# A change to a kernel

A Trainium2 kernel in raw Bass. Each change is traced through the code before it is run; then its result is given, and at the end why.

## The inputs

From the reference program:

~~~python
D_MODEL = 1024
BATCH = 1
SEQ = 256
DEPTH = 1
HEAD_DIM = 64
N_HEADS_A = D_MODEL // (2 * HEAD_DIM)
N_HEADS_B = D_MODEL // (2 * HEAD_DIM)
WIDTH_A = N_HEADS_A * HEAD_DIM
WIDTH_B = N_HEADS_B * HEAD_DIM
MIX_WIDTH = WIDTH_A + WIDTH_B
N_IDX_HEADS = 8
IDX_DIM = 64
TOPK_MAX = 256
D_FF = 2816
N_BUCKETS = 32
MAX_DISTANCE = 128
SPARSE_BLOCK = 32
SB_BLOCK = 128
N_SUBLAYERS = 3
N_MOD = 3 * N_SUBLAYERS
EPS = 1e-6
IN_SIZES = [WIDTH_A, WIDTH_A, WIDTH_A, N_IDX_HEADS * IDX_DIM, IDX_DIM, N_IDX_HEADS,
            WIDTH_B, WIDTH_B, WIDTH_B]
IN_COLS = sum(IN_SIZES)
IN_SPLITS = list(np.cumsum(IN_SIZES)[:-1])
FOURIER_GROUPS = 4
FOURIER_WIDTH = D_MODEL // 2
FOURIER_GROUP_DIM = FOURIER_WIDTH // FOURIER_GROUPS
MLA_HEADS = 8
QK_NOPE_DIM = 64
QK_ROPE_DIM = 32
V_HEAD_DIM = (D_MODEL // 2) // MLA_HEADS
Q_LORA_RANK = 384
KV_LORA_RANK = 256
Q_BLOCK = 128
ROPE_THETA = 10000.0
NORM_EPS = 1e-6
N_ADA = 9
SPLIT_1 = FOURIER_WIDTH
SPLIT_2 = SPLIT_1 + Q_LORA_RANK
def setup_inputs(seed=0):
    out = dict(first_inputs(seed))
    for name, value in second_inputs(seed + 1).items():
        if name != "x":
            out[name + "_2"] = value
    return out
def setup_inputs(seed=0):
    import zlib
    import numpy as np
    out = dict(_drawn_inputs(seed))
    spreads = {}
    factors = {'g_out_a': 5.218,
     'g_out_b': 5.179,
     'ada_b_2': 4.914,
     'ffn1_norm_2': 8.0,
     'mix_norm_2': 8.0,
     'q_norm_2': 8.0,
     'w_q_up_2': 8.0,
     'kv_norm_2': 8.0,
     'w_kv_up_2': 3.713,
     'w_mla_out_2': 3.765,
     'ffn2_norm_2': 55.033,
     'final_norm_2': 8.753}
    for name, (base, spread) in spreads.items():
        noise = np.random.default_rng([zlib.crc32(name.encode()), seed]).standard_normal(out[name].shape)
        drawn = base * np.exp(spread * noise) if base else spread * noise
        out[name] = __import__('jax').numpy.asarray(drawn.astype(out[name].dtype))
    for name, factor in factors.items():
        out[name] = (out[name] * factor).astype(out[name].dtype)
    return out
~~~

## The kernel

This version passes the check below. Parts that the changes do not touch are left out, as marked.

~~~python
from contextlib import ExitStack
import concourse.bass as bass
from concourse import mybir
F32 = mybir.dt.float32
F32R = mybir.dt.float32r
I32 = mybir.dt.int32
ALU = mybir.AluOpType
ACT = mybir.ActivationFunctionType
AX = mybir.AxisListType
P = 128
D = 1024
S = 256
T = S // P
KD = D // P
F = 2816
FC = 256
NC = F // FC
NB = 512
PIECE = 2048
H = 8
# ... lines 21 to 32 left out
SLOT_A, SLOT_B, SLOT_D, SLOT_E = 0, 1, 2, 3
# ... lines 34 to 36 left out
QL, KVL = 384, 256
def program(nc, a, out):
    ctx = ExitStack()
    with ctx:
        def sb(name, shape, dt=F32):
            return ctx.enter_context(nc.sbuf_tensor(name, shape, dt))
        def sem(name):
            return ctx.enter_context(nc.semaphore(name))
        x_res = sb("x_res", [P, T, D])
        y_row = sb("y_row", [P, T, D])
        nT = sb("nT", [P, KD, S])
        nT_hi = sb("nT_hi", [P, KD, S], F32R)
        nT_lo = sb("nT_lo", [P, KD, S], F32R)
        w_raw = sb("w_raw", [P, 3, PIECE])
# ... lines 51 to 56 left out
        gate = sb("gate", [P, 2, D])
# ... lines 58 to 66 left out
        vec_col = sb("vec_col", [P, 2, P])
        mod_col = sb("mod_col", [P, 6, 2, KD])
        c_in = sb("c_in", [P, 2, KD])
        c_act = sb("c_act", [P, 2, KD])
# ... lines 71 to 78 left out
        ps = ctx.enter_context(nc.psum_tensor("ps", [P, 8, NB], F32))
        toe_dram = nc.dram_tensor("toe_scratch", [P * 3 * P * H], F32, kind="Internal").ap()
        gate_dram = nc.dram_tensor("gate_scratch", [6, D], F32, kind="Internal").ap()
        def carve(at, *shape):
            n = 1
            for s in shape:
                n *= s
            assert at + n <= ARENA, (at, shape)
            v = arena[:, at:at + n]
            if len(shape) == 2:
                v = v.rearrange("p (a b) -> p a b", b=shape[1])
            if len(shape) == 3:
                v = v.rearrange("p (a b c) -> p a b c", b=shape[1], c=shape[2])
            return v
        mod_acc = carve(0, 2, ADA)
        acc_flat = carve(0, 2 * ADA)
        ada_raw = carve(2 * ADA, 2, ADA)
        last_gain = carve(4 * ADA, D)
# ... lines 97 to 102 stand in the diff
        gate_in = vec_rows[0:Q, 0, :].rearrange("p (k i q) -> p k i q", k=2, q=Q)
        gate_row = vec_rows[0:Q, 1, 0:2 * Q].rearrange("p (i q) -> p i q", q=Q)
        qkT = carve(0, 5, 4, S)
        TQI, TQB, TKB, TKA, TQA = range(5)
        v_row = carve(5120, 2, T, NB)
        z_sb = carve(7168, H, CAUSAL)
        u_sb = carve(10240, H, CAUSAL)
        e_sb = carve(13312, H, CAUSAL)
        score = carve(16384, CAUSAL)
        work = carve(16768, CAUSAL)
        relu = carve(17152, 4, CAUSAL)
        kw_row = h_act[:, :, 0:72]
        ki2 = sil[:, :, 0:P]
        kiT = h_act[:, 0, :]
        wi = stat[:, 32:48]
# ... lines 118 to 136 left out
        x_hi = w_hi[:, SLOT_D, :].rearrange("p (k n) -> p k n", n=S)
        x_lo = w_lo[:, SLOT_D, :].rearrange("p (k n) -> p k n", n=S)
        raw_loaded = [sem(f"raw_loaded{s}") for s in range(4)]
        hi_ready = [sem(f"hi_ready{s}") for s in range(4)]
        lo_ready = [sem(f"lo_ready{s}") for s in range(4)]
        w_used = [sem(f"w_used{s}") for s in range(4)]
        small_loaded = sem("small_loaded")
        rel_loaded = sem("rel_loaded")
        x_loaded = sem("x_loaded")
        const_ready = sem("const_ready")
        pool_step = sem("pool_step")
        c_loaded = sem("c_loaded")
        c_ready = sem("c_ready")
        vec_tr = sem("vec_tr")
        vec_ready = sem("vec_ready")
        toe_mm = sem("toe_mm")
        toe_sb = sem("toe_sb")
        toe_stored = sem("toe_stored")
# ... lines 155 to 161 stand in the diff
        folded = sem("folded")
        fold_mm = sem("fold_mm")
        gate_vecs = sem("gate_vecs")
        gate_small = sem("gate_small")
        gate_stored = sem("gate_stored")
        gate_loaded = [sem(f"gate_loaded{s}") for s in range(2)]
        last_loaded = sem("last_loaded")
        sq_done = sem("sq_done")
        ki_sq = sem("ki_sq")
        rms_done = sem("rms_done")
        y_ready = sem("y_ready")
        n_tr = sem("n_tr")
        n_ready = sem("n_ready")
        n_hi = sem("n_hi")
        n_lo = sem("n_lo")
# ... lines 177 to 215 left out
        FIRST_B = {"F0": SLOT_B, "F1": SLOT_B, "F2": SLOT_B, "F3": SLOT_D}
# ... lines 217 to 231 left out
        FOLDS = ["shift", "scale", "F0", "F0 late", "F1", "F2", "F2 late", "F3"]
        fold_cols = {
            "shift": [(0, 0, 0, 0)],
# ... lines 235 to 239 left out
            "F2 late": [(ADA, 1, 6, 5), (ADA + D, 1, 7, 5)],
        }
        fold_gates = {"F0": [0], "F0 late": [1], "F1": [0, 1], "F2 late": [0], "F3": [0]}
        b1, b2 = a["b_ada"][0], a["ada_b_2"][0]
        gates = {
            "F0": [(0, b1[2 * D:3 * D], 0, a["g_post"][0, 0], 0.5), (ADA, b1[5 * D:6 * D], 1, a["g_post"][0, 1], 1.0)],
            "F1": [(0, b1[8 * D:9 * D], 0, a["g_post"][0, 2], 0.5), (ADA + 2 * D, b2[2 * D:3 * D], 0, None, 0.5)],
            "F2": [(2 * D, b2[5 * D:6 * D], 1, None, 1.0)],
            "F3": [(0, b2[8 * D:9 * D], 0, None, 0.5)],
        }
        n_gates = {"F0": 0, "F1": 2, "F2": 4, "F3": 5}
        n_vecs = {"F0": 4, "F1": 7, "F2": 8, "F3": 9}
        gate_uses = {"F0": (0, 1), "M1": (1, 1), "F1": (0, 2), "F2": (0, 3), "M2": (1, 2), "F3": (0, 4)}
        def fold_bank(group):
            return 1 if group in ("shift", "scale") else (7 if group.endswith("late") else 3)
# ... lines 255 to 262 stand in the diff
        w_out = a["w_out"][0].rearrange("(k p) n -> p k n", p=P)
        w_out2 = a["w_out_2"][0].rearrange("(k p) n -> p k n", p=P)
        GROUPS1 = [("vb", 3144), ("qi", 1536), ("qb", 2120), ("kb", 2632), ("ka", 512), ("qa", 0), ("va", 1024)]
        KI = 1
        GROUPS2 = {"q": (512, QL), "kv": (896, KVL + ROPE), "uf": (0, NB), **{f"g{i}": (1184 + NB * i, NB) for i in range(4)}}
        ORDER2 = ["q 0", "q 1", "kv 0", "kv 1", "uf 0", "uf 1", "g0 0", "g0 1", "g1 0", "q_up 0", "q_up 1", "g1 1",
                  "g2 0", "g2 1", "g3 0", "fourier 0", "g3 1", "mla 0", "fourier 1", "mla 1",
                  "out 0 0", "out 0 1", "out 1 0", "out 1 1"]
        AFTER = {"F0": "M1", "M1": "F1", "F1": "F2", "F2": "M2", "M2": "F3", "F3": "end"}
        POST = {"F0": 0, "M1": 1, "F1": 2}
        RMS = [f"F0 {t}" for t in range(T)]
        for stage, after in AFTER.items():
            if stage == "M1":
                RMS += ["index keys", "M1 out b", "M1 out a"]
            if stage == "M2":
# ... lines 278 to 280 left out
        PAIRS = KD // 2
        TRB = {"F0": 0, "M1": 8, "O1": 16, "F1": 20, "F2": 28, "M2": 36, "O2": 44, "F3": 48}
        def raw(s, n=PIECE):
            return e_raw[:, 0:n] if s == SLOT_E else w_raw[:, s, 0:n]
# ... lines 285 to 295 left out
        def gate_up(f, half, c):
            first = isinstance(c, int) and c == 0
            if half:
                if first:
                    return FIRST_B[f], B0[f] if FIRST_B[f] == SLOT_B else D0[f]
                return SLOT_B, c + (B0[f] if FIRST_B[f] == SLOT_B else B0[f] - 1)
            if first:
                return SLOT_E, STAGES.index(f)
            return SLOT_A, c + (A0[f] - 1)
        def down_piece(f, c):
            if isinstance(c, int) and c == NC - 1:
                return SLOT_A, A0[f] + NC - 1
            return SLOT_D, c + (D0[f] if FIRST_B[f] == SLOT_B else D0[f] + 1)
        def piece2(name):
            i = ORDER2.index(name)
            if i == 0:
                return SLOT_E, STAGES.index("M2")
            return (SLOT_B, B0["M2"] + i // 2) if i % 2 else (SLOT_A, A0["M2"] + i // 2 - 1)
        SEQ1 = [(0, 0), (1, 0), "ki"] + [(half, g) for g in range(1, 7) for half in (1, 0)] + ["out 1 0", "out 1 1", "out 0 0", "out 0 1"]
        SLOTS1 = [SLOT_E, SLOT_B] + [(SLOT_A, SLOT_D, SLOT_B)[i % 3] for i in range(len(SEQ1) - 2)]
        def seq1(what):
            i = SEQ1.index(what)
            s = SLOTS1[i]
            base = {SLOT_A: A0["M1"], SLOT_B: B0["M1"], SLOT_D: D0["M1"], SLOT_E: STAGES.index("M1")}[s]
# ... lines 320 to 324 left out
        kv_up = SLOT_D, D0["M2"]
# ... lines 326 to 333 left out
        def x_junk(half):
            return sil[:].rearrange("p t n -> p (t n)") if half == 0 else gate[:, 0, 0:NB]
        prob4 = prob.rearrange("p a (b n) -> p (a b) n", n=NB)
        def rms_ready(e, name):
            e.wait_ge(rms_done, RMS.index(name) + 1)
# ... lines 339 to 345 left out
        def _(sp):
            def raw_free(s, use):
                wait(sp, lo_ready[s], use)
                settle(use)
            def settle(v):
                if not isinstance(v, int):
                    sp.sem_inc(sp_settled, 1)
            def load(s, use, parts):
                raw_free(s, use)
                for dst, src in parts:
                    sp.dma_start(dst, src).then_inc(raw_loaded[s], 16)
            def load_k4(s, use, src, k0, c0, n, nk=4):
                dst = raw(s, nk * n).rearrange("p (k n) -> p k n", n=n)
                m = nk // 2
                load(s, use, [(dst[:, 0:m], src[:, k0:k0 + m, c0:c0 + n]),
                              (dst[:, m:nk], src[:, k0 + m:k0 + nk, c0:c0 + n])])
            def load_gu(f, half, c):
                wg, wu, _ = ffn_w[f]
                s, use = gate_up(f, half, c)
                dst = raw(s).rearrange("p (k g n) -> p k g n", g=2, n=FC)
                raw_free(s, use)
                for g, w in enumerate((wg, wu)):
                    src = w.rearrange("(k p) n -> p k n", p=P)[:, 4 * half:4 * half + 4, bass.ds(c * FC, FC)]
                    sp.dma_start(dst[:, :, g, :], src).then_inc(raw_loaded[s], 16)
            def load_down(f, c):
                s, use = down_piece(f, c)
                src = ffn_w[f][2].rearrange("(c p) n -> p c n", p=P)
                dst = raw(s).rearrange("p (k n) -> p k n", n=D)
                raw_free(s, use)
                for j in range(2):
                    sp.dma_start(dst[:, j], src[:, bass.ds(c * 2 + j, 1), :].rearrange("p a n -> p (a n)")
                                 if not isinstance(c, int) else src[:, c * 2 + j, :]).then_inc(raw_loaded[s], 16)
            def load_ada(f, half, j):
                if half >= len(ada_steps[f]):
                    return
                w, c0, n, _ = ada_steps[f][half]
                src = w.rearrange("(p j) n -> p j n", j=KD)
                wait(sp, ada_done[half], j + n_ada[f])
                settle(j)
                sp.dma_start(ada_raw[:, half, 0:n], src[:, bass.ds(j, 1), c0:c0 + n].rearrange("p a n -> p (a n)")
                             if not isinstance(j, int) else src[:, j, c0:c0 + n]).then_inc(ada_loaded[half], 16)
            def ffn_loads(f, next_e, next_b):
                if f != "F0":
# ... lines 389 to 396 stand in the diff
                    load_ada(f, 0, c - 1)
                    load_ada(f, 1, c - 1)
                    load_gu(f, 0, c + 1)
                    load_gu(f, 1, c + 1)
                chunk(1)
                with sp.Fori(2, KD + 1) as c:
                    chunk(c)
                load_down(f, NC - 3)
                if f == "F0":
                    sp.wait_ge(vec_tr, 1)
                else:
                    sp.wait_ge(gate_small, n_gates[f])
                for i, (_, b, _, post, _) in enumerate(gates[f]):
                    sp.dma_start(gate_in[:, 0, i, :], b.rearrange("(r q) -> r q", q=Q)).then_inc(gate_vecs, 16)
                    if post is not None:
                        sp.dma_start(gate_in[:, 1, i, :], post.rearrange("(r q) -> r q", q=Q)).then_inc(gate_vecs, 16)
                load_gu(f, 0, NC - 1)
                load_gu(f, 1, NC - 1)
                load_down(f, NC - 2)
                next_e()
                load_down(f, NC - 1)
                next_b()
            sp.dma_start(c_in[:, 0, :], a["c"].rearrange("a (p j) -> (a p) j", j=KD)).then_inc(c_loaded, 16)
            sp.dma_start(c_in[:, 1, :], a["c_2"].rearrange("a (p j) -> (a p) j", j=KD)).then_inc(c_loaded, 16)
            sp.dma_start(rel_in[0:BUCKETS, :], a["rel_bias"]).then_inc(rel_loaded, 16)
# ... lines 422 to 450 stand in the diff
                .then_inc(toe_stored, 16)
            def group1(g, half):
                load_k4(*piece1(half, g), w_in, 4 * half, GROUPS1[g][1], NB)
            def load2(name):
                s, use = piece2(name)
                what, *at = name.split()
                h = int(at[0])
                if what in GROUPS2:
                    load_k4(s, use, w_in2, 4 * h, *GROUPS2[what])
                elif what == "q_up":
                    dst = raw(s, 3 * QL).rearrange("p (k n) -> p k n", n=QL)
                    src = a["w_q_up_2"][0].rearrange("(k p) n -> p k n", p=P)[:, :, h * QL:(h + 1) * QL]
                    load(s, use, [(dst[:, 0:2], src[:, 0:2]), (dst[:, 2:3], src[:, 2:3])])
                elif what == "out":
                    load_k4(s, use, w_out2, 4 * h, int(at[1]) * NB, NB)
# ... lines 466 to 469 left out
            dst = raw(ki_piece[0], KD * 72).rearrange("p (k n) -> p k n", n=72)
            load(*ki_piece, [(dst[:, 4 * j:4 * j + 4], w_in[:, 4 * j:4 * j + 4, 2048:2120]) for j in range(2)])
            for i in range(1, len(GROUPS1)):
                for half in (1, 0):
                    group1(i, half)
                if i == KI + 1:
                    sp.wait_ge(n_lo, TRB["M1"] + 2 * PAIRS)
                    pitch = H * CAUSAL
                    for h in range(H):
                        skew = bass.AP(toe_dram.tensor, toe_dram.offset + h * CAUSAL + P - 1, [[pitch - 1, P], [1, S]])
                        sp.dma_start(bias[:, h, :], skew).then_inc(bias_loaded, 16)
            for h, n in ((1, 0), (1, 1), (0, 0), (0, 1)):
                load_k4(*out1[h, n], w_out, 4 * h, n * NB, NB)
            sp.wait_ge(oa_mm, 1)
# ... lines 484 to 487 left out
            sp.wait_ge(h_done, 2 * NORM["M2"])
            sp.dma_start(dft[:], a["dft_s"].rearrange("(k p) n -> p k n", p=P)).then_inc(dft_loaded, 16)
            sp.dma_start(dftd[:], a["dft_d"].rearrange("p (k n) -> p k n", n=P)).then_inc(dft_loaded, 16)
            wkv = a["w_kv_up_2"][0].rearrange("(k p) n -> p k n", p=P)
            dst = raw(SLOT_D).rearrange("p (k n) -> p k n", n=D)
# ... lines 493 to 497 left out
            sp.wait_ge(om_mm, H)
# ... lines 499 to 501 left out
            sp.wait_ge(lo_ready[SLOT_E], len(STAGES))
            sp.dma_start(last_gain, a["final_norm_2"].rearrange("(a n) -> a n", a=1).broadcast_to([P, D]))\
                .then_inc(last_loaded, 16)
            for t in range(T):
                sp.wait_ge(y_ready, 12 + t + 1)
                sp.dma_start(out[0, t * P:(t + 1) * P, :], y_row[:, t, :]).then_inc(out_stored, 16)
            sp.wait_ge(out_stored, 16 * T)
        @block.gpsimd
        def _(pool):
# ... lines 511 to 534 left out
            def spread_gate(f, i):
# ... lines 536 to 540 left out
                pool.dma_start(gate[:, buf, :], gate_dram[n:n + 1].broadcast_to([P, D])).then_inc(gate_loaded[buf], 16)
# ... lines 542 to 546 left out
            rms("index keys", stat[:, 14:16], stat[:, 12:14], ki_sq, 1)
# ... lines 548 to 580 left out
        def _(act):
# ... lines 582 to 586 left out
            def norm_square(f, t):
                r = NORM[f]
                if r:
                    act.wait_ge(h_done, 2 * r - 1 + t)
                else:
                    act.wait_ge(x_loaded, 16 * T)
                act.activation(y_row[:, t, :], x_res[:, t, :], ACT.Square, scale=D ** -0.5, accum_out=stat[:, t:t + 1]).then_inc(sq_done, 1)
# ... lines 594 to 603 left out
            def boundary(stage, then=lambda: None):
# ... lines 605 to 607 left out
                norm_square(f, 0)
                if stage in POST:
                    output_squares(stage, 1)
                if f == "end":
                    norm_square(f, 1)
                    return
                norm_hi(f, 0, range(1))
                norm_square(f, 1)
# ... lines 616 to 618 left out
            def body(f, c, extra=None):
                i = FFN.index(f) * NC
                split_hi(*down_piece(f, c - 1))
                if isinstance(c, int) and c == 1:
                    act.wait_ge(row_tr, FFN.index(f) + 1)
# ... lines 624 to 629 left out
                split_hi(*(down_piece(f, c) if isinstance(c, int) and c == NC - 1 else gate_up(f, 0, c + 1)))
                used(act, gate_up(f, 1, c))
# ... lines 632 to 634 left out
                if not (isinstance(c, int) and c == NC - 1):
                    split_hi(*gate_up(f, 1, c + 1))
            def row_silu_out(f):
                i = FFN.index(f)
                act.wait_ge(row_mm, STAGES.index(f) + 1)
                act.activation(sil[:, 0, :], ps[:, 0, 0:FC], ACT.Silu).then_inc(row_silu, 1)
                used(act, gate_up(f, 1, 0))
                act.activation(sil[:, 1, :], ps[:, 1, 0:FC], ACT.Silu).then_inc(silu_done, 1)
            def ffn(f, next_e=None, next_b=None, n=PIECE):
                row_silu_out(f)
                split_hi(*gate_up(f, 1, 1))
# ... lines 646 to 649 left out
                act.wait_ge(h_ready, NC * (FFN.index(f) + 1))
# ... lines 651 to 654 left out
            act.activation(c_act[:], c_in[:], ACT.Silu).then_inc(c_ready, 1)
            for blk, rows in enumerate((
                [("b_ada", 72), ("g_pre", 24), ("g_out_a", 4), ("g_out_b", 4)],
                [("ada_b_2", 72), ("ffn1_norm_2", 8), ("mix_norm_2", 8), ("ffn2_norm_2", 8), ("q_norm_2", 3), ("kv_norm_2", 2)],
            )):
                at = 0
                for name, n in rows:
                    v = a[name]
                    v = v.rearrange("a b n -> (a b n)") if len(v.shape) == 3 else v.rearrange("a n -> (a n)")
                    act.dma_start(vec_rows[at:at + n, blk, :], v.rearrange("(r q) -> r q", q=P)).then_inc(small_loaded, 16)
                    at += n
            act.dma_start(gki[:], a["g_kidx"].broadcast_to([P, DH])).then_inc(small_loaded, 16)
            act.dma_start(freq[:], a["inv_freq"].broadcast_to([P, 16])).then_inc(small_loaded, 16)
            act.dma_start(pos_i[:], a["positions_2"].rearrange("a (t p) -> p (a t)", p=P), allow_slow_non_contiguous=True)\
                .then_inc(small_loaded, 16)
# ... lines 670 to 677 stand in the diff
            norm_hi("F0", 0, range(1, PAIRS))
            split_hi(*gate_up("F0", 0, 1))
            norm_hi("F0", 1, range(PAIRS))
            ffn("F0", piece1(0, 0), piece1(1, 0))
            boundary("F0")
            def transposed_group(g, i):
                used(act, piece1(0, g))
                for b in range(2):
                    copy(qkT[:, i, 2 * b:2 * b + 2, :],
                         ps[:, 2 * (g % 2) + b, :].rearrange("p (k n) -> p k n", n=S)).then_inc(grp_out, 1)
            def row_group(g, i):
                used(act, piece1(0 if g else 1, g))
                for t in range(T):
                    copy(v_row[:, i, t, :], ps[:, 2 * (g % 2) + t, :]).then_inc(grp_out, 1)
            def out_squares(half, i):
# ... lines 693 to 696 left out
            split_hi(*ki_piece, KD * 72)
# ... lines 698 to 758 left out
            split_hi(*gate_up("F1", 0, 0))
            split_hi(*gate_up("F1", 1, 0))
            boundary("M1", lambda: split_hi(*gate_up("F1", 0, 1)))
            ffn("F1", gate_up("F2", 0, 0), gate_up("F2", 1, 0))
            boundary("F1", lambda: split_hi(*gate_up("F2", 0, 1)))
# ... lines 764 to 843 left out
            for j in range(KD // 2):
# ... lines 845 to 851 left out
            split_hi(*gate_up("F3", 0, 0))
            split_hi(*gate_up("F3", 1, 0))
            boundary("M2", lambda: split_hi(*gate_up("F3", 0, 1)))
# ... lines 855 to 857 left out
        def _(dve):
# ... lines 859 to 863 left out
            def split_lo(s, use, n=PIECE):
                dve.wait_ge(hi_ready[s], use + 1)
                dve.tensor_tensor(lo(s, n), raw(s, n), hi(s, n).bitcast(F32), ALU.subtract).then_inc(lo_ready[s], 1)
            def norm_row(f, t):
                rms_ready(dve, f"{f} {t}")
                dve.tensor_scalar(y_row[:, t, :], x_res[:, t, :], stat[:, 8 + t:9 + t], None, ALU.mult).then_inc(y_ready, 1)
# ... lines 870 to 880 left out
            def fold(acc, at, dst):
                return dve.tensor_reduce(dst, acc[:, at:at + D].rearrange("p (r q) -> p r q", q=Q), AX.X, ALU.add,
                                         apply_transpose=True)
            def fold_all(group):
                f = group.split()[0]
                for half in range(len(ada_steps[f])):
                    dve.wait_ge(ada_done[half], n_ada[f] + KD)
                for i, (at, *_) in enumerate(fold_cols.get(group, [])):
                    last = fold(acc_flat, at, folds[:, i, :])
# ... lines 890 to 892 left out
            def mods_out(f):
                dve.wait_ge(fold_mm, FOLDS.index(f) + 1)
                for i, (_, blk, m, r) in enumerate(fold_cols.get(f, [])):
                    kind = 1 if m % 3 == 0 else 0
                    for a in range(P // Q):
                        rows = slice(a * Q, (a + 1) * Q)
                        last = dve.tensor_tensor(mod_col[rows, r, kind, :], ps[rows, fold_bank(f), i * Q + a:(i + 1) * Q:P // Q],
                                                 vec_col[rows, blk, KD * m:KD * m + KD], ALU.add)
                    link(last)
                    if not kind:
                        g = gain_at.get(r, (0, 72))
                        link(dve.scalar_tensor_tensor(mod_col[:, r, 0, :], mod_col[:, r, 0, :], 1.0,
                                                      vec_col[:, g[0], g[1]:g[1] + KD], ALU.add, ALU.mult))
            def gate_out(group, i):
# ... lines 907 to 909 left out
                dve.wait_ge(fold_mm, FOLDS.index(group) + 1)
# ... lines 911 to 920 left out
            def ada(f, half, j):
# ... lines 922 to 926 left out
                if isinstance(j, int):
                    dve.tensor_scalar(acc, ada_raw[:, half, 0:n], c_act[:, blk, 0:1], None, ALU.mult).then_inc(ada_done[half], 1)
                else:
                    dve.wait_ge(ada_done[half], j + n_ada[f])
                    dve.scalar_tensor_tensor(acc, ada_raw[:, half, 0:n], c_act[:, blk, bass.ds(j, 1)], acc, ALU.mult, ALU.add)\
                        .then_inc(ada_done[half], 1)
            def body(f, c, mods=False, hook=None, extra=None):
                i = FFN.index(f) * NC
                split_lo(*down_piece(f, c - 1))
# ... lines 936 to 943 left out
                if extra:
                    split_lo(*extra)
                split_lo(*(down_piece(f, c) if isinstance(c, int) and c == NC - 1 else gate_up(f, 0, c + 1)))
# ... lines 947 to 951 left out
                if not (isinstance(c, int) and c == NC - 1):
                    split_lo(*gate_up(f, 1, c + 1))
            def row_h(f):
                i = FFN.index(f)
# ... lines 956 to 960 left out
            def ffn(f, next_e=None):
                split_lo(*gate_up(f, 0, 1))
                row_h(f)
                split_lo(*gate_up(f, 1, 1))
# ... lines 965 to 967 left out
                with dve.Fori(2, KD + 1) as c:
# ... lines 969 to 971 left out
                dve.wait_ge(ht_hi, NC * (FFN.index(f) + 1))
                dve.tensor_tensor(nT_lo[:, 0:2, :], h_act[:], nT_hi[:, 0:2, :].bitcast(F32), ALU.subtract).then_inc(ht_lo, 1)
            def gated(stage, t, n):
# ... lines 975 to 981 left out
                return dve.tensor_tensor(y_row[:, t, cols], ps[:, output_at(stage, t) + n, :], gate[:, gate_uses[stage][0], cols], ALU.mult)
# ... lines 983 to 989 left out
            def boundary(stage, next_b=None):
                f = AFTER[stage]
                if next_b:
                    split_lo(*next_b)
# ... lines 994 to 1001 left out
                norm_row(f, 0)
# ... lines 1003 to 1009 left out
                norm_row(f, 1)
# ... lines 1011 to 1013 left out
                for pair in range(1, PAIRS):
                    norm_cols(f, 1, pair)
                    norm_lo(f, 1, pair - 1)
                norm_lo(f, 1, PAIRS - 1)
            def vectors():
                dve.wait_ge(vec_tr, 1)
                for b in range(2):
                    dve.tensor_copy(vec_col[:, b, 0:VECS[b]], ps[:, 7, b * P:b * P + VECS[b]]).then_inc(vec_ready, 1)
            dve.wait_ge(rel_loaded, 32)
            dve.tensor_copy(rel_bc[0:BUCKETS], rel_in[0:BUCKETS, :].rearrange("p (h o) -> p h o", o=1)
                            .broadcast_to([BUCKETS, H, P])).then_inc(rel_ready, 1)
            dve.wait_ge(const_ready, 2)
            link(dve.tensor_reduce(pick[:, 0:Q], ident[:].rearrange("p (r q) -> p q r", q=Q), AX.X, ALU.add))
            dve.tensor_copy(pick[:, Q:P].rearrange("p (r q) -> p r q", q=Q),
                            pick[:, 0:Q].rearrange("p (o q) -> p o q", o=1).broadcast_to([P, P // Q - 1, Q])).then_inc(pick_ready, 1)
# ... lines 1029 to 1066 stand in the diff
            norm_cols("F0", 0, 1)
            norm_lo("F0", 0, 0)
            norm_lo("F0", 0, 1)
            split_lo(*gate_up("F0", 1, 0))
            for pair in (2, 3):
                norm_cols("F0", 0, pair)
                norm_lo("F0", 0, pair)
            norm_cols("F0", 1, 0)
            for pair in range(1, PAIRS):
                norm_cols("F0", 1, pair)
                norm_lo("F0", 1, pair - 1)
            norm_lo("F0", 1, PAIRS - 1)
            ffn("F0", piece1(0, 0))
            boundary("F0", piece1(1, 0))
            split_lo(*ki_piece, KD * 72)
            split_lo(*piece1(1, 1))
            fold_all("F0 late")
            split_lo(*piece1(0, 1))
# ... lines 1085 to 1090 left out
            split_lo(*piece1(1, 2))
            rms_ready(dve, "index keys")
# ... lines 1093 to 1100 left out
            split_lo(*piece1(0, 2))
            split_lo(*piece1(1, 3))
# ... lines 1103 to 1113 left out
            def topk(first, last):
                for r in range(first, last):
                    for t in (1, 0):
                        cols = slice(0, S) if t else slice(S, CAUSAL)
                        src = score if r == 0 else work
                        dve.max(stat[:, 48 + 8 * t:56 + 8 * t], src[:, cols]).then_inc(top_found, 1)
                    for t in (1, 0):
                        cols = slice(0, S) if t else slice(S, CAUSAL)
                        src = score if r == 0 else work
                        dve.wait_ge(top_found, 2 * r + 2 - t)
                        dve.match_replace(out=work[:, cols], in_to_replace=stat[:, 48 + 8 * t:56 + 8 * t],
                                          in_values=src[:, cols], imm_value=DONE).then_inc(top_taken, 1)
                    dve.wait_ge(top_taken, 2 * r + 2)
            split_lo(*piece1(0, 3))
            dve.wait_ge(score_causal, 1)
            topk(0, 2)
            split_lo(*piece1(1, 4))
            topk(2, 5)
            split_lo(*piece1(0, 4))
            topk(5, TOPK // 8)
            dve.tensor_scalar(work[:], work[:], DONE, OFF, ALU.not_equal, ALU.mult).then_inc(sel_ready, 1)
            split_lo(*piece1(1, 5))
            dve.wait_ge(bias_loaded, 16 * H)
            dve.wait_ge(mask_ready, 1)
            for cols, src in ((slice(0, S), bias[:, :, :]), (slice(S, CAUSAL), bias[:, :, P:S])):
                w = work[:, cols]
                n = w.shape[1]
                link(dve.tensor_tensor(u_sb[:, :, cols], src, w.rearrange("p (o n) -> p o n", o=1).broadcast_to([P, H, n]), ALU.add))
            split_lo(*piece1(0, 5))
            dve.wait_ge(z_ln, 3)
            dve.scalar_tensor_tensor(e_sb[:], z_sb[:], 0.0, e_sb[:], ALU.max, ALU.add).then_inc(u_ready, 1)
            split_lo(*piece1(1, 6))
            split_lo(*piece1(0, 6))
# ... lines 1147 to 1151 left out
            for h in range(H):
                if h == 4:
                    split_lo(*out1[1, 0])
# ... lines 1155 to 1166 left out
            split_lo(*out1[1, 1])
# ... lines 1168 to 1199 left out
            split_lo(*out1[0, 0])
            out_half(6, 0, 2, nT)
            out_lo(0, 2, nT)
            split_lo(*out1[0, 1])
            split_lo(*gate_up("F1", 0, 0))
            split_lo(*gate_up("F1", 1, 0))
            boundary("M1")
            ffn("F1", gate_up("F2", 0, 0))
            boundary("F1", gate_up("F2", 1, 0))
# ... lines 1209 to 1211 left out
            def lo2(name):
                split_lo(*piece2(name), {"q": 4 * QL, "kv": 4 * (KVL + ROPE), "q_up": 3 * QL}.get(name.split()[0], PIECE))
# ... lines 1214 to 1232 left out
            split_lo(*kv_up)
# ... lines 1234 to 1237 left out
            for k in (3, 4, 0, 1, 2):
                src = ps[:, (6, 6, 7, 7, 5)[k], (k % 2) * S:(k % 2 + 1) * S]
                dst = nT[:, k, :] if k < 3 else h_act[:, k - 3, :]
                dve.tensor_scalar(dst, src, vec_col[:, 1, 96 + k:97 + k], None, ALU.mult).then_inc(lat_out, 1)
# ... lines 1242 to 1260 left out
            for t in range(T):
                kr = k_row[:, t, :].rearrange("p (h d) -> p h d", d=QH)
                for o, src in ((QK, k_rot), (QK + 16, k_rot2)):
                    link(dve.tensor_copy(kr[:, :, o:o + 16], src[:, t, :].rearrange("p (o r) -> p o r", o=1).broadcast_to([P, H, 16])))
# ... lines 1265 to 1366 left out
            split_lo(*gate_up("F3", 0, 0))
            split_lo(*gate_up("F3", 1, 0))
# ... lines 1369 to 1377 left out
        def _(pe):
            def mm3(o, xh, xl, wh, wl, start, stop):
                pe.matmul(o, xh, wh, start=start, stop=False, skip_group_check=True)
                pe.matmul(o, xh, wl, start=False, stop=False, skip_group_check=True)
                return pe.matmul(o, xl, wh, start=False, stop=stop, skip_group_check=True)
# ... lines 1383 to 1407 left out
            def col_group(s, half, bank, first_norm=None, first_half=0):
                for k in range(4):
                    kk = 4 * half + k
                    norm_waits(first_norm, range(T), kk)
                    for i in range(4):
                        o = ps[:, bank + i // 2, (i % 2) * S:(i % 2 + 1) * S]
                        cols = slice(k * NB + i * P, k * NB + (i + 1) * P)
                        pe.matmul(o, hi(s)[:, cols], nT_hi[:, kk, :], start=(half == first_half and k == 0 and i % 2 == 0),
                                  stop=False, skip_group_check=True)
                        pe.matmul(o, hi(s)[:, cols], nT_lo[:, kk, :], start=False, stop=False, skip_group_check=True)
                        last = pe.matmul(o, lo(s)[:, cols], nT_hi[:, kk, :], start=False,
                                         stop=(half != first_half and k == 3), skip_group_check=True)
                return last
            def gate_up_half(f, half, c):
                s, use = gate_up(f, half, c)
# ... lines 1423 to 1428 left out
            def body(f, c, mid=None, end=None):
                i = FFN.index(f) * NC
# ... lines 1431 to 1449 left out
            def last_downs(f):
                i = FFN.index(f) * NC
# ... lines 1452 to 1479 left out
            def row_transposes(f):
                pe.wait_ge(h_ready, NC * FFN.index(f) + 1)
# ... lines 1482 to 1485 left out
            def sum_folds(f):
                pe.wait_ge(folded, FOLDS.index(f) + 1)
                n = len(fold_cols.get(f, []))
                if n:
                    last = pe.matmul(ps[:, fold_bank(f), 0:n * Q], pick,
                                     folds[:, 0:n, :].rearrange("p n r -> p (n r)"), start=True, stop=True)
                for i in fold_gates.get(f, []):
                    last = pe.matmul(ps[0:Q, gate_bank(f), i * Q:(i + 1) * Q], gate_folds[:, i, :], pick[:, 0:Q], start=True, stop=True)
                last.then_inc(fold_mm, 1)
            def ffn(f):
                first_rows(f, [gate_up(f, half, 0) for half in range(2)], NB, (0, 1))
                body(f, 1, mid=lambda: row_transposes(f))
                with pe.Fori(2, NC - 2) as c:
                    body(f, c)
                body(f, NC - 2, end=lambda: sum_folds(f))
                body(f, NC - 1)
                last_downs(f)
            pe.wait_ge(const_ready, 2)
            pe.wait_ge(rel_ready, 1)
            for h in range(H):
                if h >= 4:
# ... lines 1507 to 1533 stand in the diff
            def group_free(g):
                wait(pe, grp_out, 2 * (g - 1))
            def group_half(g, half, first_norm=None):
                s, use = piece1(half, g)
                weights(s, use)
                col_group(s, half, 2 * (g % 2), first_norm, 1 if g >= KI else 0).then_inc(w_used[s], 1)
            def value_half(g, half):
                s, use = piece1(half, g)
                weights(s, use)
                row_group(s, [ps[:, 2 * (g % 2) + t, :] for t in range(T)], NB, None, 4 * half,
                          start=(half == 1), stop=(half == 0)).then_inc(w_used[s], 1)
            def head(i, h):
                return qkT[DH * (h % 2):DH * (h % 2) + DH, i, h // 2, :]
            first_rows("M1", [piece1(half, 0) for half in range(2)], NB, (0, 1))
            weights(*ki_piece)
            for k in range(KD):
                for t in range(T):
                    last = mm3(ps[:, 4 + t, 0:72], nT_hi[:, k, t * P:(t + 1) * P], nT_lo[:, k, t * P:(t + 1) * P],
                               hi(ki_piece[0])[:, k * 72:(k + 1) * 72], lo(ki_piece[0])[:, k * 72:(k + 1) * 72],
                               start=(k == 0), stop=(k == KD - 1))
            last.then_inc(w_used[ki_piece[0]], 1)
            sum_folds("F0 late")
# ... lines 1556 to 1566 left out
            for h in range(H):
# ... lines 1568 to 1571 left out
                pe.matmul(ps[:, 4 + h % 4, 0:S], q[:, P:S], k, start=True, stop=True, skip_group_check=True)
                pe.matmul(ps[:, 4 + h % 4, S:CAUSAL], q[:, 0:P], k[:, 0:P], start=True, stop=True,
                          skip_group_check=True).then_inc(idx_mm, 1)
# ... lines 1575 to 1581 left out
            for h in range(H):
# ... lines 1583 to 1587 left out
                pe.matmul(ps[:, 4 + h % 4, 0:S], k[:, 0:P], q, start=True, stop=True, skip_group_check=True)
                pe.matmul(ps[:, 4 + h % 4, S:CAUSAL], k[:, P:S], q[:, P:S], start=True, stop=True,
                          skip_group_check=True).then_inc(z_mm, 1)
# ... lines 1591 to 1595 left out
            for h in range(H):
# ... lines 1597 to 1601 left out
                pe.matmul(b[:, 0:CAUSAL], tri[:], e_sb[:, h, :], start=True, stop=False, skip_group_check=True)
                pe.matmul(b[:, P:S], ones[:], e_sb[:, h, S:CAUSAL], start=False, stop=True,
                          skip_group_check=True).then_inc(r_mm, 1)
            def logits(heads):
                for h in heads:
# ... lines 1607 to 1611 left out
                    pe.matmul(ps[:, 4 + h % 4, 0:S], q[:, P:S], k, start=True, stop=True, skip_group_check=True)
                    pe.matmul(ps[:, 4 + h % 4, S:CAUSAL], q[:, 0:P], k[:, 0:P], start=True, stop=True,
                              skip_group_check=True).then_inc(l_mm, 1)
# ... lines 1615 to 1620 left out
            for h in range(H):
                v = [v_row[:, 1, s, h * DH:(h + 1) * DH] for s in range(2)]
                o = [ps[:, 2 + t, h * DH:(h + 1) * DH] for t in range(T)]
                pe.matmul(o[0], z_sb[:, h, 0:P], v[0], start=True, stop=True, skip_group_check=True)
                pe.matmul(o[1], z_sb[:, h, P:S], v[0], start=True, stop=False, skip_group_check=True)
                last = pe.matmul(o[1], z_sb[:, h, S:CAUSAL], v[1], start=False, stop=True, skip_group_check=True)
# ... lines 1627 to 1638 left out
            def probs_times_v(h):
# ... lines 1640 to 1642 left out
                pe.matmul(o[1], e_sb[:, h, 0:P], v[0], start=True, stop=False, skip_group_check=True)
                pe.matmul(o[1], e_sb[:, h, P:S], v[1], start=False, stop=True, skip_group_check=True)
                return pe.matmul(o[0], e_sb[:, h, S:CAUSAL], v[0], start=True, stop=True, skip_group_check=True)
# ... lines 1646 to 1682 left out
            sum_folds("F2 late")
# ... lines 1684 to 1708 left out
            for t in range(T):
                for n in range(2):
                    for k in range(2):
                        last = mm3(ps[:, 4 + 2 * t + n, :], hT_hi[:, k, t * P:(t + 1) * P], hT_lo[:, k, t * P:(t + 1) * P],
                                   w_hi[:, SLOT_D, k * D + n * NB:k * D + (n + 1) * NB],
                                   w_lo[:, SLOT_D, k * D + n * NB:k * D + (n + 1) * NB], start=(k == 0), stop=(k == 1))
            last.then_inc(w_used[SLOT_D], 1)
# ... lines 1716 to 1725 left out
            for g in range(4):
                o = ps[:, 4 + g // 2, (g % 2) * S:(g % 2 + 1) * S]
                pe.matmul(o, dftd[:, 0, :], cu[:, g, 0:S], start=True, stop=False, skip_group_check=True)
                last = pe.matmul(o, dftd[:, 1, :], cu[:, g, S:2 * S], start=False, stop=True, skip_group_check=True)
# ... lines 1730 to 1733 left out
            for i in range(8):
                src = k_row if i < 4 else q_row
# ... lines 1736 to 1739 left out
                for j in range(2):
                    h = 2 * (i % 4) + j
                    for t in range(T):
                        last = pe.transpose(ps[0:QH, 4 + i % 4, j * S + t * P:j * S + (t + 1) * P],
                                            src[:, t, h * QH:(h + 1) * QH], ident[:])
# ... lines 1745 to 1749 left out
            def scores(h):
                if h >= 3:
                    pe.wait_ge(s_exp, 2 * (h - 2))
                for t in range(T):
                    last = pe.matmul(ps[:, 4 + h % 3, t * S:(t + 1) * S], qT[0:QH, h, t * P:(t + 1) * P], kT[0:QH, h, :],
                                     start=True, stop=True, skip_group_check=True)
                last.then_inc(s_mm, 1)
            def weighted(h):
                pe.wait_ge(sT_out, h + 1)
                for t in range(T):
                    for k in range(2):
                        last = pe.matmul(ps[:, 2 + t, h * DH:(h + 1) * DH], probT[:, h % 2, k * S + t * P:k * S + (t + 1) * P],
                                         kv_row[:, k, h * P + QK:(h + 1) * P], start=(k == 0), stop=(k == 1),
                                         skip_group_check=True)
# ... lines 1764 to 1868 left out
~~~

## The check

Each version is built for the chip and then run in the instruction-level simulator with its race detector on. The run must end, and the outputs must be finite and agree with the reference within bounds. A version can fail by a data race, a semaphore race, a deadlock, NaN or inf, wrong values, a read of memory that it has not written, or a refusal by the build. The simulator fills memory that was never written with NaN and refuses most reads of bytes that still belong to an earlier tile. The race detector takes semaphore waits and drains, with what follows from them, as order. Queue order serves between TensorE's matmuls and transposes, except in the row-tile case below; on another engine it does not order a compute instruction's write after an earlier compute instruction's read, whatever the distance. It also counts as data races, when nothing orders them, two engines on one PSUM bank and 32-partition quadrant, reads included; two matmuls from different row tiles of one tiling mode into one bank and quadrant; and two Pool instructions in which different Q7 cores both read or both write the same 16 partitions, the cores being counted from each operand's start partition. A wait on an engine's compute instruction covers its earlier compute instructions. Most reads of SBUF or PSUM bytes last written under another tensor's name are refused, padding included.

## Change 1, to the kernel above

~~~diff
--- before.py
+++ after.py
@@ -97,6 +97,8 @@
         e_raw = carve(4 * ADA, PIECE)
         first_acc = nT[:, 0:2 * D // S, :].rearrange("p k n -> p (k n)")
         first_raw = carve(2 * ADA, 3, 2 * D)
+        first_at = [first_raw[:, 0], first_raw[:, 1], first_raw[:, 2], w_raw[:, SLOT_D], gate[:].rearrange("p a n -> p (a n)"),
+                    w_raw[:, SLOT_A], first_raw[:, 0], first_raw[:, 1]]
         pick = carve(18688, P)
         folds = carve(18688 + P, 4, Q)
         gate_folds = vec_rows[:, 1, 2 * Q:4 * Q].rearrange("p (i q) -> p i q", q=Q)
@@ -155,7 +157,7 @@
         bias_loaded = sem("bias_loaded")
         rel_ready = sem("rel_ready")
         first_sum, shift_mm, last_row = map(sem, ["first_sum", "shift_mm", "last_row"])
-        first_loaded = [sem(f"first_loaded{s}") for s in range(3)]
+        first_loaded = [sem(f"first_loaded{i}") for i in range(KD)]
         ada_loaded = [sem(f"ada_loaded{s}") for s in range(2)]
         ada_done = [sem(f"ada_done{s}") for s in range(2)]
         pick_ready = sem("pick_ready")
@@ -255,8 +257,9 @@
         def gate_bank(group):
             return 6 if group.endswith("late") else 2
         n_ada = {"F0": 0, "F1": 8, "F2": 16, "F3": 24}
-        FIRST = [(0, 0), (0, 1), (0, 2), (0, 3), (1, 0), (1, 1), (1, 2), (1, 3)]
-        ON_PE = 2
+        FIRST = [(0, 0), (0, 1), (0, 2), (1, 0), (0, 3), (1, 1), (1, 2), (1, 3)]
+        SUMMED = [0, 1, 3, 5, 6, 7]
+        ON_PE = [2, 4]
         gain_at = {1: (0, 80), 2: (0, 88), 3: (1, 72), 4: (1, 80), 5: (1, 88)}
         w_in = a["w_in"][0].rearrange("(k p) n -> p k n", p=P)
         w_in2 = a["w_in_2"][0].rearrange("(k p) n -> p k n", p=P)
@@ -389,8 +392,8 @@
                     load_gu(f, 0, 1)
                 load_gu(f, 1, 1)
                 if f == "F0":
-                    sp.wait_ge(first_sum, KD - 2)
-                    sp.wait_ge(shift_mm, 2)
+                    sp.wait_ge(first_sum, len(SUMMED))
+                    sp.wait_ge(shift_mm, len(ON_PE))
                 wait(sp, h_done, 2 * NORM[f])
                 def chunk(c):
                     load_down(f, c - 1)
@@ -422,29 +425,27 @@
             sp.dma_start(onehot[0:BUCKETS, :], a["onehot"]).then_inc(rel_loaded, 16)
             src = w1.rearrange("(p j) n -> p j n", j=KD)
             def load_first(i):
-                if i >= 3:
-                    j = i - 3
-                    if j in (2, 3):
-                        sp.wait_ge(shift_mm, j - 1)
-                    else:
-                        sp.wait_ge(first_sum, j + 1 if j < 2 else j - 1)
+                if i >= 6:
+                    sp.wait_ge(first_sum, i - 5)
                 m, q = FIRST[i]
                 if i < KD - 1:
-                    sp.dma_start(first_raw[:, i % 3, :].rearrange("p (j n) -> p j n", n=D), src[:, 2 * q:2 * q + 2, m * D:(m + 1) * D])\
-                        .then_inc(first_loaded[i % 3], 16)
+                    sp.dma_start(first_at[i].rearrange("p (j n) -> p j n", n=D), src[:, 2 * q:2 * q + 2, m * D:(m + 1) * D])\
+                        .then_inc(first_loaded[i], 16)
                     return
                 for row in range(2):
-                    sp.dma_start(first_raw[:, i % 3, row * D:(row + 1) * D], src[:, 2 * q + row, m * D:(m + 1) * D])\
-                        .then_inc(last_row if row else first_loaded[i % 3], 16)
-            for i in range(3):
+                    sp.dma_start(first_at[i][:, row * D:(row + 1) * D], src[:, 2 * q + row, m * D:(m + 1) * D])\
+                        .then_inc(last_row if row else first_loaded[i], 16)
+            for i in range(2):
                 load_first(i)
             for t in range(T):
                 sp.dma_start(x_res[:, t, :], a["x"][0, t * P:(t + 1) * P, :]).then_inc(x_loaded, 16)
-            for i in range(3, KD - 1):
+            for i in range(2, 4):
                 load_first(i)
             load_gu("F0", 0, 0)
-            load_first(KD - 1)
+            for i in range(4, KD):
+                load_first(i)
             load_gu("F0", 1, 0)
+            sp.wait_ge(first_sum, SUMMED.index(5) + 1)
             load_gu("F0", 0, 1)
             sp.wait_ge(toe_sb, H)
             sp.dma_start(toe_dram.rearrange("(p n) -> p n", p=P), toe_bc.rearrange("p h n -> p (h n)"))\
@@ -670,8 +671,9 @@
             for h in range(H):
                 act.wait_ge(toe_mm, h + 1)
                 copy(toe_bc[:, h, :], ps[:, h % 4, 0:CAUSAL]).then_inc(toe_sb, 1)
-            for t in range(T):
-                norm_square("F0", t)
+                if h == 5:
+                    for t in range(T):
+                        norm_square("F0", t)
             split_hi(*gate_up("F0", 0, 0))
             norm_hi("F0", 0, range(1))
             split_hi(*gate_up("F0", 1, 0))
@@ -1029,38 +1031,39 @@
             dve.wait_ge(c_ready, 1)
             def first_piece(i, acc):
                 m, q = FIRST[i]
-                done = i if i < 2 else i - 2
                 for row in range(2):
                     if i == KD - 1 and row:
                         dve.wait_ge(last_row, 16)
                     else:
-                        dve.wait_ge(first_loaded[i % 3], 16 * (i // 3 + 1))
-                    src, c = first_raw[:, i % 3, row * D:(row + 1) * D], c_act[:, 0, 2 * q + row:2 * q + row + 1]
+                        dve.wait_ge(first_loaded[i], 16)
+                    src, c = first_at[i][:, row * D:(row + 1) * D], c_act[:, 0, 2 * q + row:2 * q + row + 1]
                     if q == 0 and row == 0:
                         link(dve.tensor_scalar(acc, src, c, None, ALU.mult))
                         continue
                     if row == 0:
-                        dve.wait_ge(first_sum, done)
+                        dve.wait_ge(first_sum, SUMMED.index(i))
                     last = dve.scalar_tensor_tensor(acc, src, c, acc, ALU.mult, ALU.add)
                     if row == 0:
                         link(last)
                 last.then_inc(first_sum, 1)
-            first_piece(0, first_acc[:, 0:D])
-            first_piece(1, first_acc[:, 0:D])
+            shift_acc, scale_acc = first_acc[:, 0:D], first_acc[:, D:2 * D]
+            first_piece(0, shift_acc)
+            first_piece(1, shift_acc)
             dve.wait_ge(first_sum, 2)
             fold(first_acc, 0, folds[:, 0, :]).then_inc(folded, 1)
+            for t in range(T):
+                norm_row("F0", t)
+            first_piece(3, scale_acc)
+            split_lo(*gate_up("F0", 0, 0))
             vectors()
-            for t in range(T):
-                norm_row("F0", t)
-            first_piece(4, first_acc[:, D:2 * D])
+            dve.wait_ge(vec_ready, 2)
             mods_out("shift")
-            dve.wait_ge(shift_mm, 2)
+            first_piece(5, scale_acc)
+            first_piece(6, scale_acc)
+            dve.wait_ge(shift_mm, len(ON_PE))
             link(dve.tensor_tensor(mod_col[:, 0, 1, :], ps[:, 0, 0:KD], mod_col[:, 0, 1, :], ALU.add))
-            first_piece(5, first_acc[:, D:2 * D])
-            first_piece(6, first_acc[:, D:2 * D])
-            split_lo(*gate_up("F0", 0, 0))
-            first_piece(7, first_acc[:, D:2 * D])
-            dve.wait_ge(first_sum, KD - 2)
+            first_piece(7, scale_acc)
+            dve.wait_ge(first_sum, len(SUMMED))
             fold(first_acc, D, folds[:, 0, :]).then_inc(folded, 1)
             mods_out("scale")
             norm_cols("F0", 0, 0)
@@ -1507,27 +1510,28 @@
                     pe.wait_ge(toe_sb, h - 3)
                 pe.matmul(ps[:, h % 4, 0:CAUSAL], rel_bc[0:BUCKETS, h, :], onehot[0:BUCKETS, :], start=True, stop=True)\
                     .then_inc(toe_mm, 1)
-            pe.wait_ge(toe_sb, H)
+            def shift_piece(i):
+                m, q = FIRST[i]
+                pe.wait_ge(first_loaded[i], 16)
+                for row in range(2):
+                    for k in range(KD):
+                        at = row * D + k * P
+                        last = pe.matmul(ps[:, 0, k:k + 1], first_at[i][:, at:at + P], c_act[:, 0, 2 * q + row:2 * q + row + 1],
+                                         start=(i == ON_PE[0] and row == 0 and k == 0), stop=(i == ON_PE[1] and row == 1),
+                                         skip_group_check=True)
+                last.then_inc(shift_mm, 1)
+            pe.wait_ge(c_ready, 1)
+            pe.wait_ge(toe_sb, 5)
+            shift_piece(ON_PE[0])
             pe.wait_ge(small_loaded, SMALL)
             for b in range(2):
                 last = pe.transpose(ps[:, 7, b * P:b * P + VECS[b]], vec_rows[0:VECS[b], b, :], ident[0:VECS[b], 0:VECS[b]])
             last.then_inc(vec_tr, 1)
+            pe.wait_ge(pick_ready, 1)
+            pe.wait_ge(toe_sb, H)
+            sum_folds("shift")
+            shift_piece(ON_PE[1])
             pe.wait_ge(vec_ready, 2)
-            def shift_piece(i):
-                m, q = FIRST[i]
-                pe.wait_ge(first_loaded[i % 3], 16 * (i // 3 + 1))
-                for row in range(2):
-                    for k in range(KD):
-                        at = row * D + k * P
-                        last = pe.matmul(ps[:, 0, k:k + 1], first_raw[:, i % 3, at:at + P], c_act[:, 0, 2 * q + row:2 * q + row + 1],
-                                         start=(i == ON_PE and row == 0 and k == 0), stop=(i == ON_PE + 1 and row == 1),
-                                         skip_group_check=True)
-                last.then_inc(shift_mm, 1)
-            pe.wait_ge(c_ready, 1)
-            shift_piece(2)
-            shift_piece(3)
-            pe.wait_ge(pick_ready, 1)
-            sum_folds("shift")
             norm_transposes("F0", 0)
             sum_folds("scale")
             ffn("F0")
~~~

### Trace

1. The hunks in order.
 - `first_at`: eight landing places: three `first_raw` rows, `w_raw[:, SLOT_D]`, `gate`, `w_raw[:, SLOT_A]`, then `first_raw` rows 0 and 1 again.
 - `first_loaded`: eight semaphores in place of three.
 - `FIRST` reordered; `SUMMED = [0,1,3,5,6,7]`; `ON_PE = [2, 4]`.
 - `ffn_loads`: waits become `first_sum` 6 and `shift_mm` 2.
 - `load_first`: new waits, new interleaving with `x_res` and the weights, plus a wait on `first_sum` 4 before `load_gu("F0", 0, 1)`.
 - ScalarE: both `norm_square("F0", t)` move between toe copies 5 and 6.
 - VectorE: order of pieces, `norm_row`, `split_lo`, `vectors`, `mods_out`.
 - TensorE: `shift_piece(2)` goes before the vector transposes, `shift_piece(4)` after `sum_folds("shift")`; banks 0, 1 and 7.

2. Sizes. `first_raw` rows hold 2*D = 2048 floats. `w_raw[:, s]` has PIECE = 2048, and `gate` has 2*1024 = 2048 after its rearrange. Each splits into `(j n)` with n = 1024. No tensor is added; the five extra semaphores stay small against the 256 on the core, of which some are reserved. The full count cannot be formed, because some declarations are left out.

3. Does the reordered table still cover every weight row once? Shift, m = 0: pieces 0 and 1 are q 0 and 1 on VectorE; pieces 2 and 4 are q 2 and 3 on TensorE. Scale, m = 1: pieces 3, 5, 6, 7 are q 0, 1, 2, 3. All eight (m, q) pairs appear once, with m = 1 entirely in `SUMMED`. Piece 3 has q = 0, so its `tensor_scalar` initialises `scale_acc`, as piece 0 does for `shift_acc`.

4. Counts of `first_sum`. VectorE runs 0, 1, 3, 5, 6, 7. Row 0 waits on `SUMMED.index(i)`: piece 1 on 1, piece 5 on 3, piece 6 on 4, piece 7 on 5. Each equals the increments of all preceding pieces. Within a piece, row 0 goes through `link` before row 1. The first fold waits for 2, the second for 6 = `len(SUMMED)`. The accumulators are therefore ordered.

5. Load completion. Each `first_loaded[i]` gets exactly one DMA of 16, and readers wait for 16. Piece 7 puts row 0 on `first_loaded[7]` and row 1 on `last_row`; `first_piece` waits on `last_row` only for `i == KD - 1 and row`. None of these semaphores has two transfers in flight, so the DMA page's warning about shared counts does not bite here.

6. Reuse of landing places.
 - Piece 6 overwrites piece 0: `sp.wait_ge(first_sum, i - 5)` gives 1, piece 0's increment on its row 1 read, which covers its row 0 read.
 - Piece 7 overwrites piece 1 and waits for 2.
 - `w_raw[:, SLOT_A]`, piece 5: the next writer is `load_gu("F0", 0, 1)`. `SUMMED.index(5) + 1` is 4, reached by 0, 1, 3, 5.
 - `w_raw[:, SLOT_D]`, piece 3: the next printed writer is `load_down(f, 0)` in `chunk(1)`, after `first_sum` 6.
 - `first_raw[:, 2]`, piece 2: `ada_raw` is loaded after `shift_mm` 2.
 - E and B loads touch none of these.

7. Does anything write `gate` before TensorE has read piece 4? The Pool DMA in `spread_gate` needs the F0 gate rows, made from `fold_mm` 3 (`FOLDS.index("F0") + 1`). That increment is issued on TensorE in `ffn`, after `shift_piece(4)`, and a wait on it covers earlier TensorE work. The Pool lines between are left out; the printed data path orders it. Whether a left-out view (for instance `rel_bc` or `onehot`) lies in `gate` or SLOT_D is not printed.

8. Bank 0. Toe matmuls use bank h % 4, so heads 0 and 4 use bank 0. `pe.wait_ge(toe_sb, 5)` means copies 0 to 4 are complete, including ScalarE's last read of bank 0. ScalarE then reads banks 1, 2, 3 while `shift_piece(2)` writes bank 0: different banks. The vector transposes write bank 7. The collision question closes on that wait.

9. Does the split shift accumulation survive the interruption? The first matmul of piece 2 has `start` true and clears bank 0's bits. Columns 1 to 7 then find clear bits and overwrite; later ones add. Between pieces come transposes to bank 7 and `sum_folds("shift")` with `start=True` in bank 1. The PSUM page limits the clearing to the bank written, so bank 0 keeps its bits and partial sums. Piece 4 has no start and adds. VectorE reads `ps[:, 0, 0:KD]` after `shift_mm` 2.

10. Bank 1. `sum_folds("shift")` follows `toe_sb` H, so head 5's copy is done. `mods_out("shift")` reads bank 1 after `fold_mm` 1 while TensorE is on bank 0. `sum_folds("scale")` writes bank 1 after `folded` 2, which VectorE raises after those reads. `folds[:, 0, :]` is rewritten by the second fold after `fold_mm` 1 was awaited, so TensorE's read is done. Bank 7 is read by `vectors()`, and `pe.wait_ge(vec_ready, 2)` still stands before `norm_transposes`.

11. Is `vec_col` complete before `mods_out("shift")`? Program order is no fence for VectorE's read after write, as the VectorE page warns. `dve.wait_ge(vec_ready, 2)` is placed right after `vectors()`, and both copies increment it. The shift sum reads `mod_col` after the `link(last)` inside `mods_out`. Closed.

12. Moved norms. `norm_square` waits for `x_loaded` 32; SP issues both x loads after pieces 0 and 1 with no wait in front. It writes `y_row` and `stat`. `norm_row` waits for `rms_done`, so the overwrite of `y_row` follows the square. The relative order of `sq_done` increments is unchanged.

13. Cycles?
 - TensorE's `shift_piece(2)` needs piece 2, loaded without a wait.
 - VectorE needs `toe_mm` progress only through the norms: head 5's matmul needs `toe_sb` 2, so it flows.
 - `split_lo(gate_up("F0", 0, 0))` needs ScalarE's split of slot E; ScalarE gets there after toe copies and the squares, and SP issues that load before piece 4.
 - `vectors()` needs `vec_tr`, after piece 2 and small loads.
 - `mods_out("shift")` needs `fold_mm` 1, from fold 1, `pick_ready` and `toe_sb` 8.
 - SP stops at `first_sum` 4 having already issued pieces 5, 6, 7 and both c = 0 weight loads. Piece 5 needs nothing later from SP.
 - TensorE piece 4 was loaded without a wait.
 - ScalarE's `norm_hi("F0", 0, range(1))` waits for `norm_cols`, whose predecessors need none of its later work.
 No cycle appears.

14. The earlier `split_lo` writes slot E's low copy while pieces 5 to 7 are unread. `hi(s)` and `lo(s)` for slot E are defined in left-out lines. ScalarE's `hi` write was already unordered with the pieces; for `lo`, nothing printed places it over `first_raw` or the accumulator in `nT`. `norm_cols` overwrites `nT` only after `mods_out("scale")`, which awaits `fold_mm` 2 and so the second fold.

15. Weighing. The riskiest new accesses are the weights landing in `w_raw` SLOT_A and in `gate`; the first closes on `sp.wait_ge(first_sum, SUMMED.index(5) + 1)`, the second on `fold_mm` following `shift_piece(4)`. The new bank 0 write closes on `pe.wait_ge(toe_sb, 5)`. Counts, coverage and order agree. The remaining risk is an unseen alias. The forecast is that the version passes.

Verdict before the run: it passes the check (chance of passing: 83 in 100).

### Result

The version passed the check. It also gave the right result on a Trainium2 chip.

## Why change 1 passed

A near version failed with a data race:

~~~text
RaceCondition: Single-core race (core 0)
READ(vec_col) without proper synchronization with prior op WRITE(vec_col) which is DVE instruction #14, but this READ is only synchronized with DVE instructions through #11.
Prior Instruction I-1706 : DVE TensorCopy wait:S[vec_tr]>=1 out=[dt.float32@vec_col_set:[[256, 128], [1, 104]]] in=[dt.float32@ps_set+3584:[[4096, 128], [1, 104]]]  update:S[vec_ready]++1
Current Instruction I-1709 : DVE TensorTensor wait:S[fold_mm]>=1 out=[dt.float32@mod_col_set+8:[[96, 32], [1, 8]]] in=[dt.float32@ps_set+512:[[4096, 32], [4, 8]], dt.float32@vec_col_set:[[256, 32], [1, 8]]] op=AluOpType.add 
~~~

From that version to this one:

~~~diff
--- before.py
+++ after.py
@@ -1057,4 +1057,5 @@
             split_lo(*gate_up("F0", 0, 0))
             vectors()
+            dve.wait_ge(vec_ready, 2)
             mods_out("shift")
             first_piece(5, scale_acc)
~~~

The easiest place to break was the read of `vec_col` in `mods_out("shift")`. Before the change, VectorE had no wait on `vec_ready` there, but the `link` wait in `first_piece(4, ...)`, between `vectors()` and `mods_out("shift")`, covered both copies. TensorE ran `pe.wait_ge(vec_ready, 2)` before `sum_folds("shift")`, so VectorE's wait for `fold_mm` 1 also carried the completion of both `vectors()` copies. The change moves `sum_folds("shift")` ahead of that TensorE wait, so `fold_mm` 1 no longer implies `vec_ready` 2, and it moves the first scale piece with its `link` ahead of `vectors()`. The new `dve.wait_ge(vec_ready, 2)` between `vectors()` and `mods_out("shift")` restores the order.

The near version differs only by that line. Its message names the pair: the TensorCopy I-1706, which writes 104 columns of `vec_col` and increments `vec_ready`, and the TensorTensor I-1709, which waits only for `fold_mm` and reads eight of those columns. The read was ordered through DVE instruction #11, while the writer was #14. The deciding rule is that a VectorE read after a VectorE write needs a semaphore wait or an explicit drain; the Trainium skill's VectorE page says the DRAIN after every VectorE op does not make it safe, and the message applies it.

The other new risks close too: `pe.wait_ge(toe_sb, 5)` frees bank 0, and `SUMMED.index(5) + 1` protects piece 5 in SLOT_A.

The trace in hindsight. The forecast was right. Step 11 decided it: it asked whether `vec_col` was complete and closed that on the new wait, the line whose removal raced. It did not note that the old protection passed through TensorE's wait and `fold_mm`, and through the `link` in the old `first_piece(4, ...)`. Step 13 has one false sentence: it says that VectorE needs `toe_mm` progress only through the norms. `vectors()` needs `vec_tr`, which TensorE raises after `toe_sb` 5, and `mods_out("shift")` needs `fold_mm` 1, which comes after `toe_sb` 8, as that step's own later line says. Neither makes a cycle, so the verdict stands. Recounted: `first_sum` gates 1 to 6, `toe_sb` 5, and `fold_mm` 1, 2 and 3 agree with the code. Step 6's claim that the E load misses `first_raw` rests on ADA, whose value is not printed; steps 7 and 14 rest on left-out aliases and Pool lines. The simulator's pass settles those doubts for the checker, and the chip run gave the right result.

To carry over. When a reordering moves a TensorE wait behind an instruction whose semaphore VectorE uses, check which VectorE writes were ordered through that wait, and that a wait or an explicit drain on VectorE still covers them before it reads them back.
